# A change to a kernel

A Trainium2 kernel in Tile. Each change is traced through the code before it is run; then its result is given, and at the end why.

## The inputs

From the reference program:

~~~python
D_MODEL = 2048
BATCH = 1
SEQ = 512
DEPTH = 1
D_MIX = D_MODEL
POOL_WIDTH = D_MIX // 2
SSM_WIDTH = D_MIX - POOL_WIDTH
POOL_WINDOWS = (2, 4, 8, 16)
N_POOL_GROUPS = len(POOL_WINDOWS)
POOL_GROUP = POOL_WIDTH // N_POOL_GROUPS
SSM_GROUP = 16
N_SSM_GROUPS = SSM_WIDTH // SSM_GROUP
SSM_STATE = 64
PLE_DIM = 256
EPS = 1e-6
DT_MIN = 1e-3
DT_MAX = 1e-1
A_RE_MAX = -1e-4
HEAD_DIM = 128
N_HEADS_TOTAL = D_MODEL // HEAD_DIM
N_HEADS_A = N_HEADS_TOTAL // 2
N_HEADS_B = N_HEADS_TOTAL - N_HEADS_A
DIFF_QK_DIM = HEAD_DIM // 2
WIDTH_A = N_HEADS_A * HEAD_DIM
WIDTH_B = N_HEADS_B * HEAD_DIM
MIX_WIDTH = WIDTH_A + WIDTH_B
IN_PROJ_WIDTH = 3 * WIDTH_A + 3 * WIDTH_B
DILATED_PATTERNS = ((128, 1), (512, 4), (2048, 16))
D_FF = -(-8 * D_MODEL // (3 * 256)) * 256
ROPE_THETA = 10000.0
RMS_EPS = 1e-6
Q_BLOCK = 128
_drawn_inputs = setup_inputs
def setup_inputs(seed=0):
    out = dict(first_inputs(seed))
    for name, value in second_inputs(seed + 1).items():
        if name != "x":
            out[name + "_2"] = value
    return out
def setup_inputs(seed=0):
    import zlib
    import numpy as np
    out = dict(_drawn_inputs(seed))
    spreads = {}
    factors = {'norm_gain': 5.49,
     'pool_scale': 8.0,
     'a_re': 64.0,
     'a_im': 41.984,
     'log_dt': 42.064,
     'b_re': 59.024,
     'b_im': 59.128,
     'c_re': 59.432,
     'c_im': 58.4,
     'final_gain': 2.741,
     'g_pre_attn_2': 3.83,
     'g_out_a_2': 22.126,
     'lambda_k1_2': 4.821,
     'lambda_q2_2': 64.0,
     'lambda_k2_2': 64.0,
     'g_subln_b_2': 24.564,
     'g_post_attn_2': 10.019,
     'g_pre_ffn_2': 2.985,
     'g_post_ffn_2': 11.849,
     'w_ple_gate': 2.99}
    for name, (base, spread) in spreads.items():
        noise = np.random.default_rng([zlib.crc32(name.encode()), seed]).standard_normal(out[name].shape)
        drawn = base * np.exp(spread * noise) if base else spread * noise
        out[name] = __import__('jax').numpy.asarray(drawn.astype(out[name].dtype))
    for name, factor in factors.items():
        out[name] = (out[name] * factor).astype(out[name].dtype)
    return out
~~~

## The kernel

This version passes the check below. Parts that the changes do not touch are left out, as marked.

~~~python
import math
from contextlib import ExitStack
import numpy as np
import concourse.bass as bass
import concourse.tile as tile
from concourse import mybir
from concourse.masks import make_identity
F32 = mybir.dt.float32
F32R = mybir.dt.float32r
I32 = mybir.dt.int32
AF = mybir.ActivationFunctionType
ALU = mybir.AluOpType
MUL, ADD, SUB, MAX = ALU.mult, ALU.add, ALU.subtract, ALU.max
P = 128
S = 512
D = 2048
KT = D // P
DFF = 5632
EPS = 1e-6
MAGIC = 12582912.0
C1 = 6.28125
C2 = float(np.float32(np.round((2 * math.pi - C1) * 2.0**21) / 2.0**21))
C3 = float(np.float32(2 * math.pi - C1 - C2))
PI_LO = 3.1415925
def chunked(t):
    return t.rearrange("p (t k) -> p t k", t=8)
def natural(t):
    return t.rearrange("p (k t) -> p t k", t=8)
class Kernel:
    def __init__(self, ctx, tc, a, out):
        self.tc, self.nc, self.a, self.out = tc, tc.nc, a, out
        pool = lambda name, **kw: ctx.enter_context(tc.tile_pool(name=name, **kw))
        self.cp = pool("cp", bufs=1)
        self.wp = pool("wp", bufs=1)
        self.t4p = pool("t4p", bufs=30)
        self.t2p = pool("t2p", bufs=8)
        self.low = ExitStack()
        self.rowp = self.low.enter_context(tc.tile_pool(name="rowp", bufs=1))
        self.bigp = self.low.enter_context(tc.tile_pool(name="bigp", bufs=1))
        self.mmp = pool("mmp", bufs=5, space=bass.MemoryType.PSUM)
        self.auxp = pool("auxp", bufs=3, space=bass.MemoryType.PSUM)
# ... lines 42 to 58 left out
        wp = self.a["w_pool"].rearrange("o g c d -> (o g) c d")
# ... lines 60 to 92 left out
        self.at = self.loaded = self.halved = 0
        self.raw, self.wts = {}, {}
    NU, NS, STAY = DFF // 256, 3, 6
    def down_order(self, q):
        return range(0, DFF // P, 2) if q % 2 == 0 else range(DFF // P - 2, -1, -2)
    KP = 2
    BATCHES = (("b", 0), ("b", 1), ("a", 0), ("a", 1))
    def side(self, steps, ticks, least=1):
        steps = list(steps)
        self.sides.append([steps, max(len(steps) / ticks, least), 0])
        return self.sides[-1]
    def tick(self):
        for s in self.sides:
            s[2] += s[1]
            n = math.ceil(s[2] - 1e-9)
            for f in s[0][:n]:
                if f is not None:
                    f()
            s[0], s[2] = s[0][n:], s[2] - n
        self.sides = [s for s in self.sides if s[0]]
    def finish(self, s):
        for f in s[0]:
            if f is not None:
                f()
        s[0] = []
    @staticmethod
    def steps(g, n):
        def rest():
            for _ in g:
                pass
        return [lambda: next(g, None)] * (n - 1) + [rest]
    def name(self, s):
        self.n += 1
        return f"{s}_{self.n}"
    def pair(self, s):
        return self.t4p.tile([P, 2, S], F32R, tag="t4", name=self.name(s))
    def t4(self, s, shape, dt=F32):
        return self.t4p.tile(shape, dt, tag="t4", name=self.name(s))
    def t2(self, s, shape=(P, S)):
        return self.t2p.tile(list(shape), F32, tag="t2", name=self.name(s))
    def const(self, s, shape, dt=F32):
        return self.cp.tile(list(shape), dt, tag=s, name=self.name(s))
    def wide(self, s, shape=(P, S)):
        return self.rowp.tile(list(shape), F32, tag=s, name=self.name(s))
    def mm(self):
        return self.mmp.tile([P, S], F32, tag="mm", name=self.name("mm"))
    def aux(self, s):
        return self.auxp.tile([P, S], F32, tag="aux", name=self.name(s))
    def row(self, s):
        return self.rowp.tile([P, S], F32, tag="row", name=self.name(s))
    def dram(self, s, shape):
        return self.dp.tile(list(shape), F32, tag=s, name=s)
    def tt(self, o, x, y, op):
        self.nc.vector.tensor_tensor(o, x, y, op=op)
    def ts(self, o, x, s1, op0, s2=None, op1=None):
        if op1 is None:
            self.nc.vector.tensor_scalar(o, x, s1, None, op0=op0)
        else:
            self.nc.vector.tensor_scalar(o, x, s1, s2, op0=op0, op1=op1)
    def stt(self, o, x, s, y, op0, op1):
        self.nc.vector.scalar_tensor_tensor(o, x, s, y, op0=op0, op1=op1)
    def act(self, o, x, f, **kw):
        self.nc.scalar.activation(o, x, f, **kw)
    def split(self, pr, src):
        self.nc.scalar.copy(pr[:, 0, :], src)
        self.tt(pr[:, 1, :], src, pr[:, 0, :].bitcast(F32), SUB)
    def prefetch(self, nload, nsplit):
        while self.loaded < min(nload, len(self.pieces)):
            self.load()
        while self.halved < min(nsplit, len(self.pieces)):
            for f in self.halve_steps():
                f()
    def load(self):
        nc, KP = self.nc, self.KP
        segs, k0 = self.pieces[self.loaded]
        raw = self.wp.tile([P, KP, S], F32, tag="raw", bufs=4, name=self.name("raw"))
        o = 0
        if k0 < 0:
            v = raw.rearrange("p w (b c) -> p w b c", b=4)
            for i, (w, c0) in enumerate(segs):
                rows = lambda k: slice(k * P, k * P + P)
                nc.sync.dma_start(v[:, i, 0:2], w[rows(k0 + 8), c0:c0 + 256].rearrange("p (b c) -> p b c", b=2))
                nc.sync.dma_start(v[:, i, 3], w[rows(k0 + 16), c0:c0 + P])
                nc.sync.dma_start(v[:, i, 2], w[rows(k0 + 16), c0 + P:c0 + 256])
        else:
            for w, c0, n in segs:
                for k in self.parts(self.loaded):
                    nc.sync.dma_start(raw[:, k, o:o + n], w[(k0 + k.start) * P:(k0 + k.stop) * P, c0:c0 + n]
                                      .rearrange("(a p) n -> p a n", p=P))
                o += n
        self.raw[self.loaded] = raw
        self.loaded += 1
    def halve_steps(self):
        nc, KP, n = self.nc, self.KP, self.halved
        raw, k0 = self.raw.pop(n), self.pieces[n][1]
        self.halved += 1
        if n < len(self.pieces) - 1:
            hi = self.wp.tile([P, KP, S], F32R, tag="whi", bufs=3, name=self.name("whi"))
            lo = self.wp.tile([P, KP, S], F32R, tag="wlo", bufs=3, name=self.name("wlo"))
# ... lines 192 to 212 left out
    def halve_sums(self, n, raw, hi, lo):
        nc = self.nc
        t = self.sp.tile([P, 2, 3, P], F32, tag="T", bufs=2, name=self.name("T"))
        th, tl = (self.sp.tile([P, 2, 3, P], F32R, tag=g, bufs=3, name=self.name(g)) for g in ("thi", "tlo"))
        v, hv, lv = (x.rearrange("p w (b c) -> p w b c", b=4) for x in (raw, hi, lo))
        b = lambda i: v[:, :, i]
        def one():
            self.tt(t[:, :, 0], b(0), b(1), ADD)
            self.tt(b(1), b(1), b(2), ADD)
            nc.scalar.copy(hv, v)
        def two():
            self.tt(t[:, :, 1], t[:, :, 0], b(2), ADD)
            self.tt(t[:, :, 2], t[:, :, 1], b(3), ADD)
            nc.scalar.copy(th, t)
        self.wts[n] = (hv, lv, th, tl)
        return [one, two, lambda: self.tt(lv, v, hv.bitcast(F32), SUB), lambda: self.tt(tl, t, th.bitcast(F32), SUB)]
    def parts(self, n):
        return [slice(k, k + 1) for k in range(self.KP)] if n == 0 else [slice(0, self.KP)]
    def piece(self):
        self.prefetch(self.at + 6, self.at + 3)
        self.at += 1
        return self.wts.pop(self.at - 1)
    def gemm(self, x, tok=False, ps=None, half=None, hook=None):
        nc = self.nc
        nk = len(x)
        ps = ps or [self.mm() for _ in range(2 if tok and half is not None else 4)]
        cs = slice(0, S) if half is None else slice(half * 256, half * 256 + 256)
        def dot(i, k, a, hi, lo):
            c = slice(i * P, i * P + P)
            for j, (wt, xi) in enumerate(((hi, 0), (hi, 1), (lo, 0))):
                fl = dict(start=(k == 0 and j == 0), stop=(k == nk - 1 and j == 2))
                if tok:
                    c = slice(cs.start + i * P, cs.start + i * P + P)
                    nc.tensor.matmul(ps[i], x[k][:, xi, c], wt[:, a, :], **fl)
                else:
                    nc.tensor.matmul(ps[i][:, cs], wt[:, a, c], x[k][:, xi, cs], **fl)
        for kp in range(0, nk, self.KP):
            hi, lo = self.piece()
            if nk == self.KP:
                for i in range(4):
                    for a in range(self.KP):
                        dot(i, a, a, hi, lo)
            for a in range(self.KP):
                if hook:
                    hook(kp + a)
                if nk > self.KP:
                    for i in range(len(ps)):
                        dot(i, kp + a, a, hi, lo)
                self.tick()
        return ps
# ... lines 263 to 266 left out
        for _ in range(3):
# ... lines 268 to 275 left out
    def rsq(self, ss, n, scale=1.0 / D):
        v = self.small("rsv", 4)[:, :n]
        self.ts(v, ss, scale, MUL, EPS, ADD)
        return self.rsqrt(v, n)
    def rows(self, dst, col, n):
        ps = self.aux("rows")
        for b in range(n):
            self.nc.tensor.transpose(ps[:, b * P:(b + 1) * P], col[:, b:b + 1].to_broadcast([P, P]), self.ident)
        self.nc.vector.tensor_copy(dst, ps[:, :n * P])
    def trig(self, sn, cs, ang, shape, tag):
        t = self.t2(tag + "n", shape)
        self.ts(t, ang, 1.0 / (2 * math.pi), MUL, MAGIC, ADD)
        self.ts(t, t, MAGIC, SUB)
        r = self.t2(tag + "r", shape)
        self.stt(r, t, -C1, ang, MUL, ADD)
        self.stt(r, t, -C2, r, MUL, ADD)
        self.stt(r, t, -C3, r, MUL, ADD)
        self.ts(r, r, PI_LO, ALU.min, -PI_LO, MAX)
        self.act(sn, r, AF.Sin)
        self.stt(t, r, -1.0, r, MUL, MAX)
        self.act(cs, t, AF.Sin, scale=-1.0, bias=self.halfpi[:shape[0]])
    def exp(self, o, x, shape, tag):
        n, r, p = (self.t2(f"{tag}{q}", shape) for q in "nrp")
        b = self.t2p.tile(list(shape), I32, tag="t2", name=self.name(tag))
# ... lines 300 to 326 left out
    def load_x(self):
        self.xt = []
        for k in range(0, KT, 2):
            t = self.t4("x", [P, 2, S])
            for i in range(2):
                self.nc.sync.dma_start(t[:, i, :], self.a["xT"][(k + i) * P:(k + i + 1) * P, :])
            self.xt += [t[:, 0, :], t[:, 1, :]]
            if k < 8:
                self.prefetch(k // 2 + 1, 0)
        self.X = [None] * KT
    def scale_x(self, k):
        raw, g = self.xt[k], self.cols["norm_gain"][:, k:k + 1]
        pr = self.X[k] = self.pair("X")
        self.act(pr[:, 0, :], raw, AF.Identity, scale=g)
        self.stt(pr[:, 1, :], raw, g, pr[:, 0, :].bitcast(F32), MUL, SUB)
        if k == 0:
            self.ssx = self.wide("rxrow")
        self.sumsq(self.ssx, raw, k == 0)
    def norm_x(self):
        ps = self.aux("norm_x")
        self.colsum(ps, self.ssx)
        yield
        r1 = self.rsq(ps[:, :4], 4)
        yield
        self.r1row = self.row("r1row")
        self.rows(self.r1row, r1, 4)
    def ssm_scalars(self):
        nc, a, c = self.nc, self.a, self.const
        G = 64
        w = self.t4("ssw", [P, 14, G])
        are, aim, dt, lam, mag, ang, sn, cs, den, nre, t = (w[:, i, :] for i in range(11))
# ... lines 358 to 413 left out
    def ssm_tables(self):
        nc, a, q = self.nc, self.a, self.q
        G, N, CH = 64, 64, 16
# ... lines 417 to 444 left out
    def c_table(self, which):
        d = self.t4("d", [P, 64, 16])
        for h in range(2):
            self.nc.sync.dma_start(d[h * 64:h * 64 + 64].rearrange("p g c -> p (g c)"), self.a["cT"][which ^ h])
        neg = d if which else d[64:128]
        self.ts(neg, neg, -1.0, MUL)
        return d
    def powers(self, dst, i0, gs, m1, m2):
        ng = gs.stop - gs.start
        shp = [P, ng, 8, 16]
        tmp = self.t4("pwt", shp)
        w = lambda t: t[:, i0:i0 + 8, gs].rearrange("p i g -> p g i")[:, :, :, None].to_broadcast(shp)
        m = lambda t: t[:, gs, None, :].to_broadcast(shp)
        self.tt(dst, w(self.pr), m(m1), MUL)
        self.tt(tmp, w(self.pi), m(m2), MUL)
        self.tt(dst, dst, tmp, ADD)
    def ssm_in_steps(self, h):
        nc = self.nc
        if h == 0:
            self.XS = self.bigp.tile([P, 64, 2, 32], F32, tag="big", name="XS")
            self.U = [None] * 4
        st = [dict() for _ in range(4)]
        gs = [slice(h * 32 + j * 8, h * 32 + j * 8 + 8) for j in range(4)]
        def pw(j):
            st[j]["pw"] = self.t4("pw", [P, 8, 8, 16])
            self.powers(st[j]["pw"], 1, gs[j], self.bb1, self.bb2)
        def kk(j):
            p = st[j]["pw"]
            psk = self.aux("kk")
            for g in range(8):
                nc.tensor.matmul(psk[:, g * 16:(g + 1) * 16], p[:, g].rearrange("p i c -> p (i c)"),
                                 self.d1[:, gs[j].start + g, :], start=True, stop=True)
            self.tt(self.ksb[:, gs[j], :], psk[:, :P].rearrange("p (g c) -> p g c", g=8), self.ksb[:, gs[j], :], ADD)
            st[j]["wb"] = self.t4("wb", [P, 8, P])
        def wb(j, g4):
            ps = self.aux("wb")
            for g in range(4):
                nc.tensor.transpose(ps[:, g * P:(g + 1) * P],
                                    st[j]["pw"][:, g4 * 4 + g].rearrange("p i c -> p (i c)"), self.ident)
            nc.scalar.copy(st[j]["wb"][:, g4 * 4:g4 * 4 + 4, :], ps.rearrange("p (g m) -> p g m", g=4))
        def uu(j):
            if h == 0:
                self.U[j] = self.t4("U", [P, 2, 8, 64])
            nc.sync.dma_start(self.U[j][:, h].rearrange("p g k -> p (g k)"),
                              self.ud[h * 4 + j].rearrange("t (c n) -> (t c) n", c=16))
        def xx(j):
            ps = self.aux("xx")
            for g in range(8):
                nc.tensor.matmul(ps[:, g * 64:(g + 1) * 64], st[j]["wb"][:, g, :], self.U[j][:, h, g, :],
                                 start=True, stop=True)
            for r in range(2):
                nc.scalar.copy(self.XS[h * 64:h * 64 + 64, :, r, j * 8:j * 8 + 8].rearrange("p k g -> p g k"),
                               ps[r * 64:r * 64 + 64, :].rearrange("p (g k) -> p g k", g=8))
            st[j].clear()
# ... lines 499 to 505 left out
            def kd():
                self.kd = self.dram("kd", [2 * P - 16, 1024])
                z = self.t4("z", [P, 1024])
                nc.gpsimd.memset(z, 0.0)
                nc.gpsimd.dma_start(self.kd[P:, :], z[:P - 16, :])
                for n in range(8):
                    j, g4 = divmod(n, 2)
                    nc.gpsimd.dma_start(self.kd[:P, n * P:(n + 1) * P].rearrange("p (h n) -> p h n", h=2),
                                        self.ksb.rearrange("p (h g) c -> p h (g c)", h=2)
                                        [:, :, (j * 8 + g4 * 4) * 16:(j * 8 + g4 * 4 + 4) * 16])
            steps.append(kd)
        return steps
    def ssm_scan_steps(self):
        def step(k):
            XS = self.XS
            t0, t1 = self.small("sc0", 64, 2), self.small("sc1", 64, 2)
            t0, t1 = (t.rearrange("p (r g) -> p r g", r=2) for t in (t0, t1))
            s = XS[:, k - 1]
            self.tt(t1, s[:, ::-1, :], self.a8i, MUL)
            self.tt(t0, s, self.a8r, MUL)
            self.tt(t1, t1, XS[:, k], ADD)
            self.tt(XS[:, k], t0, t1, ADD)
        return [lambda k=k: (step(k), step(k + 1), step(k + 2)) for k in range(1, 64, 3)]
    def ssm_out_steps(self):
        nc = self.nc
        self.g = [None] * 8
        st = {}
        def init():
            self.d2 = self.c_table(1)
        def prep(j, g4):
            T = st["T", j, g4] = self.t4("T", [P, 8, 8, 16])
# ... lines 537 to 565 left out
        def fin(j, s2):
            if s2 == 0:
                st["gt", j] = self.t4("g", [P, 2, S])
            gt = [st["gt", j][:, h] for h in range(2)]
            ps = self.aux("fin")
            for b in range(4):
                nc.tensor.transpose(ps[:, b * P:(b + 1) * P], st["yv", j][:, 7 - (4 * s2 + b), :], self.ident)
            for h in range(2):
                self.act(chunked(gt[h])[:, 4 * s2:4 * s2 + 4, :],
                         ps.rearrange("p (b h k) -> p b h k", h=2, k=64)[:, :, h, :], AF.Gelu_apprx_tanh)
        def halve(f):
            self.g[f] = self.pair("g")
            self.split(self.g[f], st["gt", f % 4][:, f // 4])
# ... lines 579 to 603 left out
        st = {}
        def init():
            it = self.const("rci", [P, 16], I32)
            nc.gpsimd.iota(it, pattern=[[1, 16]], base=1, channel_multiplier=0)
            nc.vector.tensor_copy(rc, it)
            nc.vector.reciprocal(rc, rc)
        def load(f):
            st[f] = self.t2("pu")
            nc.sync.dma_start(st[f], self.pin[f * P:(f + 1) * P, :])
# ... lines 613 to 667 left out
    def w_out(self, ada):
        nc = self.nc
        self.H, self.PX = [], []
        def px(k):
            t = self.t2("p")
            nc.sync.dma_start(t, self.a["pT"][k * P:(k + 1) * P, :])
            self.PX.append(self.pair("px"))
            self.split(self.PX[k], t)
        for g in range(4):
            xs = []
            def load(f):
                xs.append(self.t2("hx"))
                nc.sync.dma_start(xs[-1], self.a["xT"][f * P:(f + 1) * P, :])
            load(4 * g)
            load(4 * g + 1)
            if g == 3:
                self.finish(ada)
                self.side([lambda k=k: px(k) for k in range(2)], 8, 0)
            ps = self.gemm(self.Y)
            for i in range(4):
# ... lines 688 to 694 left out
    def ple(self):
# ... lines 696 to 702 left out
        def evict(g, ps, pp, cs):
            sgs = [self.t2("sg") for _ in range(4)]
            for i in range(4):
                self.act(sgs[i][:, cs], ps[i][:, cs], AF.Sigmoid)
            for i in range(4):
                f = g * 4 + i
                o, sg = self.h2[f][:, cs], sgs[i]
                self.tt(sg[:, cs], pp[i][:, cs], sg[:, cs], MUL)
                self.tt(o, o, sg[:, cs], ADD)
                sq = acc[0] if f == 0 else self.t2("sq")
                self.act(sq[:, cs], o, AF.Square)
                if f == 0:
                    self.ts(acc[1][:, cs], sq[:, cs], fg2[:, f:f + 1], MUL)
                else:
                    self.tt(acc[0][:, cs], acc[0][:, cs], sq[:, cs], ADD)
                    self.stt(acc[1][:, cs], sq[:, cs], fg2[:, f:f + 1], acc[1][:, cs], MUL, ADD)
        def norm(hf):
            cs = slice(hf * 256, hf * 256 + 256)
# ... lines 721 to 726 left out
            self.ts(v[:, 0:2], v[:, 0:2], EPS, ADD)
            nc.vector.reciprocal(rv, v[:, 0:2])
            self.tt(v[:, 2:4], v[:, 2:4], rv, MUL)
            self.ts(v[:, 2:4], v[:, 2:4], EPS, ADD)
# ... lines 731 to 738 left out
        for g in range(4):
# ... lines 740 to 742 left out
            for i in range(4):
# ... lines 744 to 747 left out
                H = self.H[4 * g + i].bitcast(F32)
# ... lines 749 to 754 left out
        self.mod_begin(self.H, self.h2, self.rrow, ("final_gain", "g_pre_attn_2"), 0)
        s = self.side(self.norm_steps(norm(0), 0), 32)
        for g in (2, 3):
            evict(g, self.gemm(self.H, half=1), pps[g], slice(256, S))
        self.finish(s)
    def norm_steps(self, g, hf, lead=4):
        n = lambda: next(g, None)
        st = [None] * lead + [n, None, n, None, None, None, lambda: (n(), n())]
        return st + [lambda k=k: self.mod_step(k, hf) for k in range(KT)]
    def sumsq(self, acc, src, first, cs=slice(0, S), scale=1.0):
        if first:
            self.act(acc[:, cs], src[:, cs], AF.Square, scale=scale)
        else:
            t = self.t2("sq")
            self.act(t[:, cs], src[:, cs], AF.Square, scale=scale)
            self.tt(acc[:, cs], acc[:, cs], t[:, cs], ADD)
    def colsum(self, ps, acc, cs=slice(0, S)):
        for n, c in enumerate(range(cs.start, cs.stop, P)):
            self.nc.tensor.matmul(ps[:, n:n + 1], acc[:, c:c + P], self.ones, start=True, stop=True)
    def ada_setup(self):
        self.sc = self.const("siluc", [P, 16])
        self.tc.keep_in_program_order(self.nc.scalar.activation(self.sc, self.cols["c_2"], AF.Silu))
        self.mod = self.const("mod", [P, 96])
        q = self.quads = self.const("quads", [P, 32])
        self.tt(q, self.ident[:, 0:32], self.ident[:, 32:64], ADD)
        for b in (2, 3):
            self.tt(q, q, self.ident[:, b * 32:b * 32 + 32], ADD)
    def ada_steps(self):
        nc = self.nc
        w = self.a["w_ada_2"].rearrange("o k n -> (o k) n")
        st = {}
        def load(i):
            if i < 192 and i not in st:
                c, kp = divmod(i, 8)
                st[i] = self.t4("wa", [P, 2, S])
                ld = nc.sync.dma_start(st[i], w[kp * 256:(kp + 1) * 256, c * S:(c + 1) * S].rearrange("(a p) n -> p a n", p=P))
                if c >= 20:
                    self.tc.keep_in_program_order(ld)
        def step(c, kp):
# ... lines 794 to 796 left out
            if kp == 0:
                st["acc", c] = self.t2("ada")
            acc, t = st["acc", c], st.pop(c * 8 + kp)
            for i in range(2):
                k = 2 * kp + i
                if k == 0:
                    self.ts(acc, t[:, i, :], self.sc[:, 0:1], MUL)
                else:
                    self.stt(acc, t[:, i, :], self.sc[:, k:k + 1], acc, MUL, ADD)
        def turn(c):
            t = self.t2("adt")
            nc.vector.transpose(t, st.pop(("acc", c)))
            st["sum", c] = self.small("ada", 16, 2)
            nc.vector.tensor_reduce(st["sum", c], t.rearrange("p (b i) -> p b i", i=32), axis=mybir.AxisListType.X, op=ADD)
        def fin(c):
            ps = self.aux("fin")
            nc.tensor.matmul(ps[:32, :16], self.quads, st.pop(("sum", c)), start=True, stop=True)
            m = self.mod[:, 4 * c:4 * c + 4]
            for b in range(4):
                nc.vector.tensor_copy(m[b * 32:b * 32 + 32, :], ps[:32, :16].rearrange("p (r b) -> p b r", b=4)[:, b])
            self.tt(m, m, self.cols["b_ada_2"][:, 4 * c:4 * c + 4], ADD)
        def part(c0, c1):
            steps = []
            for c in range(c0, c1):
                for kp in range(8):
                    steps.append(lambda c=c, kp=kp: step(c, kp))
                    if kp == 1 and c > c0:
                        steps.append(lambda c=c: turn(c - 1))
                    if kp == 5 and c > c0:
                        steps.append(lambda c=c: fin(c - 1))
            return steps + [lambda: turn(c1 - 1)] + [None] * 3 + [lambda: fin(c1 - 1)]
        return part
    def mod_begin(self, dst, x, rrow, gain, i):
        co = self.const("como", [P, 16])
        self.ts(co, self.mod[:, 16 * (i + 1):16 * (i + 2)], 1.0, ADD)
        for g in gain:
            self.tt(co, co, self.cols[g], MUL)
        self.modding = (dst, x, rrow, co, self.mod[:, 16 * i:16 * (i + 1)])
    def mod_step(self, k, hf, src=None):
# ... lines 836 to 838 left out
        if src is not None:
# ... lines 840 to 843 left out
            return
        self.stt(t, x[k][:, cs], co[:, k:k + 1], rrow[:, cs], MUL, MUL)
        self.act(pr[:, 0, cs], t, AF.Identity, bias=sh[:, k:k + 1])
        self.stt(pr[:, 1, cs], t, sh[:, k:k + 1], pr[:, 0, cs].bitcast(F32), ADD, SUB)
    def attn_tables(self):
        nc, a = self.nc, self.a
        big = self.bigp.tile([P, 8, S], F32, tag="big", name="tab")
        cosA, sinA, cosB, sinB, mult, mskA, mskB, posf = (big[:, i, :] for i in range(8))
        self.tab = (cosA, sinA, cosB, sinB, mult, mskA, mskB)
        fr = self.const("freq", [P, 2])
        nc.gpsimd.dma_start(fr, a["freq"])
        pos = self.t2p.tile([P, S], I32, tag="t2", name="pos")
        nc.gpsimd.dma_start(pos, a["positions_2"].to_broadcast([P, S]))
        nc.vector.tensor_copy(posf, pos)
        for i, (cs, sn) in enumerate(((cosA, sinA), (cosB, sinB))):
            yield
# ... lines 860 to 865 left out
        yi = self.t2p.tile([P, S], I32, tag="t2", name="yi")
        nc.gpsimd.iota(yi, pattern=[[-1, S]], base=384, channel_multiplier=1)
        d = self.t2("d")
        nc.vector.tensor_copy(d, yi)
        causal, e = mskA, self.t2("e")
        self.ts(causal, d, 0.0, ALU.is_ge)
# ... lines 872 to 884 left out
    def lambdas(self):
        nc, a = self.nc, self.a
        v = self.t2("lam", [P, 4, 64])
        for i, n in enumerate(("lambda_q1_2", "lambda_k1_2", "lambda_q2_2", "lambda_k2_2")):
            nc.gpsimd.dma_start(v[:, i, :], a[n].to_broadcast([P, 64]))
        s, e = self.const("lams", [P, 2]), self.const("lame", [P, 2])
        self.tt(v[:, 0::2, :], v[:, 0::2, :], v[:, 1::2, :], MUL)
        nc.vector.tensor_reduce(s, v[:, 0::2, :], axis=mybir.AxisListType.X, op=ADD)
        self.exp(e, s, (P, 2), "elm")
        self.lam = self.const("lam", [P, 1])
# ... lines 895 to 898 left out
    def project(self, x, cs, sn, h):
        ps = self.gemm(x)
        o = self.qk()
        for i in range(4):
            self.nc.scalar.copy(o[i], ps[i])
        return o, self.rope(o, cs, sn, h)
    def qk(self):
        o = [self.t4("qk", [P, 2, S]) for _ in range(2)]
        return [o[i // 2][:, i % 2, :] for i in range(4)]
    def rope(self, o, cs, sn, h):
        def rope(i):
            u = self.t2("ru")
            for p in range(0, P, h):
                self.nc.scalar.copy(u[p:p + h], o[i][p ^ h:(p ^ h) + h])
            self.tt(u, u, sn, MUL)
            self.tt(o[i], o[i], cs, MUL)
            self.tt(o[i], o[i], u, ADD)
        return [None] + [lambda i=i: rope(i) for i in range(4)]
    def values(self, x):
        ps = self.gemm(x, tok=True)
        v = [self.t4("v", [P, 2, S]) for _ in range(2)]
        for b in range(4):
            self.nc.scalar.copy(v[b // 2][:, b % 2, :], ps[b])
        return lambda b, h: v[b // 2][:, b % 2, h * P:(h + 1) * P]
    def logits(self, qs, ks, i):
        n = (i + 1) * P
        ps = [self.aux("logits") for _ in qs]
        step = 256 if len(qs) == 2 else n
        for c in range(0, n, step):
            cs = slice(c, min(c + step, n))
            for p, q, k in zip(ps, qs, ks):
                self.nc.tensor.matmul(p[:, cs], q[:, i * P:n], k[:, cs], start=True, stop=True)
        return ps
    def probs(self, ps, i, msk, scale, den=None):
        nc = self.nc
        n = (i + 1) * P
        p, m = self.t2("p", [P, n]), self.small("m")
        nc.vector.tensor_tensor_reduce(p, ps[:, :n], msk[:, 384 - i * P:], scale=1.0, scalar=-3e38,
                                       op0=ADD, op1=MAX, accum_out=m)
        self.ts(m, m, -scale, MUL)
        kw = {} if den is None else dict(accum_out=den)
        self.act(p, p, AF.Exp, scale=scale, bias=m, **kw)
        return p
    def small(self, s, n=1, bufs=8):
        return self.cp.tile([P, n], F32, tag="sm" + s, bufs=bufs, name=self.name(s))
    def head_steps(self, kind, qs, ks, v, h, gain, f):
        nc = self.nc
        mult, mskA, mskB = self.tab[4:]
        st = {}
        def scores(i):
# ... lines 949 to 951 left out
            if kind == "a":
                p = self.probs(self.logits(qs, ks, i)[0], i, mskA, 128.0**-0.5)
                nc.vector.tensor_tensor_reduce(p, p, mult[:, 384 - i * P:], scale=1.0, scalar=0.0,
                                               op0=MUL, op1=ADD, accum_out=den)
            else:
# ... lines 957 to 959 left out
                p1 = self.probs(ps[1], i, mskB, 64.0**-0.5, d1)
                nc.vector.reciprocal(d1, d1)
                self.tt(d1, d1, den, MUL)
                self.ts(d1, d1, self.lam, MUL, -1.0, MUL)
                self.stt(p, p1, d1, p, MUL, ADD)
            st["p", i] = p
        def turn(i):
            p = st.pop(("p", i))
            pt = self.aux("turn")
            for b in range(i + 1):
                nc.tensor.transpose(pt[:, b * P:(b + 1) * P], p[:, b * P:(b + 1) * P], self.ident)
            st["pT", i] = self.t2("pT", [P, (i + 1) * P])
            nc.scalar.copy(st["pT", i], pt[:, :(i + 1) * P])
        def mix(i):
            pT = st.pop(("pT", i))
            po = self.aux("mix")
            for b in range(i + 1):
                nc.tensor.matmul(po[:, :P], pT[:, b * P:(b + 1) * P], v(b, h), start=(b == 0), stop=(b == i))
            nc.vector.tensor_copy(st["os"][:, i * P:(i + 1) * P], po[:, :P])
            junk = self.t2("oq", [P, P])
            self.act(junk, po[:, :P], AF.Square, accum_out=st["ss"][:, i:i + 1])
            if i < 3:
                return
            den, ss, os = st["den"], st["ss"], st["os"]
            nc.vector.reciprocal(den, den)
            self.tt(ss, ss, den, MUL)
            self.tt(ss, ss, den, MUL)
            r = self.rsq(ss, 4, scale=1.0 / P)
            fc = self.small("f", 4)
            self.tt(fc, r, den, MUL)
            for i in range(4):
                self.ts(os[:, i * P:(i + 1) * P], os[:, i * P:(i + 1) * P], fc[:, i:i + 1], MUL)
        def last():
            os, pm = st["os"], self.aux("last")
            for i in range(4):
                nc.tensor.transpose(pm[:, i * P:(i + 1) * P], os[:, i * P:(i + 1) * P], self.ident)
            mx = self.t2("mx")
            self.ts(mx, pm, gain, MUL)
            if self.keep:
                self.M[f] = self.pair("M")
                self.split(self.M[f], mx)
            else:
                nc.sync.dma_start(self.mixd[f * P:(f + 1) * P, :], mx)
        b = lambda g, i: lambda: g(i)
        return [(b(scores, i), b(turn, i), b(mix, i)) for i in range(4)], last
    def attn_steps(self, kind, b, heads, q, k, v):
        units = []
        for h in heads:
            if kind == "b":
                two = lambda t: [t[h][:64], t[h][64:]]
                u, last = self.head_steps("b", two(q), two(k), v, h, self.gsub, 8 + b * 4 + h)
            else:
                u, last = self.head_steps("a", [q[h]], [k[h]], v, h, self.cols["g_out_a_2"], b * 4 + h)
            units += [(*x, last if i == 3 else None) for i, x in enumerate(u)]
        steps = []
        for n in range(len(units) + 6):
            for back, which in ((0, 0), (1, 1), (2, 2), (6, 3)):
                if 0 <= n - back < len(units) and units[n - back][which]:
                    steps.append(units[n - back][which])
        return steps[:-1] + [None] * 6 + steps[-1:]
    def attention(self):
        nc = self.nc
        cosA, sinA, cosB, sinB = self.tab[:4]
        self.mixd, self.x1d = self.dram("mixd", [D, S]), self.dram("x1d", [S, D])
        self.order = [b * 4 + h + (8 if kind == "b" else 0) for kind, b in self.BATCHES for h in range(4)]
        self.M = [None] * KT
        self.keep = False
        x, fg = self.H, self.cols["final_gain"]
        def x1(f):
            t = self.t2("x1")
            self.stt(t, self.h2[f], fg[:, f:f + 1], self.rxrow, MUL, MUL)
            u = self.t2("x1t")
            nc.vector.transpose(u, t)
            for b in range(4):
                nc.gpsimd.dma_start(self.x1d[:, f * P + b * 32:f * P + b * 32 + 32].rearrange("(c p) i -> p c i", p=32),
                                  u[b * 32:b * 32 + 32, :].rearrange("p (c i) -> p c i", i=32))
        def load(f):
            t = self.t2("ml")
            nc.sync.dma_start(t, self.mixd[f * P:(f + 1) * P, :])
            self.M[f] = self.pair("M")
            self.split(self.M[f], t)
        s = self.side(self.norm_steps(self.norm1(1), 1), 32)
        q, k = self.qk(), self.qk()
        for hf in range(2):
            cs = slice(hf * 256, hf * 256 + 256)
            for o in (q, k):
                ps = self.gemm(x, half=hf)
                for i in range(4):
                    nc.scalar.copy(o[i][:, cs], ps[i][:, cs])
            if hf == 0:
                self.finish(s)
        self.side([None] * 14 + [lambda f=f: x1(f) for f in range(KT)], 60, 0)
        self.adas = self.side(self.ada(12, 20), 165, 0)
        s = None
        for n, (kind, b) in enumerate(self.BATCHES):
            t = (cosB, sinB, 32) if kind == "b" else (cosA, sinA, 64)
            if n == 3:
                break
            if n == 0:
                self.side(self.rope(q, *t) + self.rope(k, *t), 10)
            else:
                q, r = self.project(x, *t)
                self.side(r, 10)
                k, r = self.project(x, *t)
                self.side(r, 10)
            v = self.values(x)
            if s:
                self.finish(s)
            s = self.side(self.attn_steps(kind, b, range(4), q, k, v), (47, 47, 31)[n])
        v = self.values(x)
        qk, r = self.project(x, *t)
        self.finish(s)
        self.keep = True
        self.side([None] * 2 + [lambda f=f: load(f) for f in self.order[:12]], 14)
        s = self.side(r + self.attn_steps(kind, b, (0, 1), qk[:2], qk[2:], v), 16)
        qk, r = self.project(x, *t)
        self.finish(s)
        self.side(r + [None] * 6 + self.attn_steps(kind, b, (2, 3), [0, 0] + qk[:2], [0, 0] + qk[2:], v), 13)
        self.modding = self.H = None
    def w_out2(self):
        nc, tc = self.nc, self.tc
        M = Lazy(self.M, self.order)
        co = self.const("cogt", [P, 16])
        self.tt(co, self.mod[:, 32:48], self.cols["g_post_attn_2"], MUL)
        corow = [self.row("rrow")] + [self.wide(s) for s in ("rxrow", "acc1", "acc2")]
        self.side([None] * 2 + [lambda g=g: self.rows(corow[g], co[:, 4 * g:4 * g + 4], 4) for g in range(4)], 12)
        x = [[self.t4("mo", [P, 2, S]) for _ in range(2)] for _ in range(4)]
        mo = lambda b, g: x[b][g // 2][:, g % 2, :]
        ss = self.ss = self.const("ssf", [P, 2, 4, 4])
        self.x2d = self.dram("x2d", [S, D])
        def evict(g, ps, b0):
            for i, p in enumerate(ps):
                self.act(self.t2("sq"), p, AF.Square, accum_out=ss[:, 0, b0 + i, g:g + 1])
                self.tt(mo(b0 + i, g), p, corow[g], MUL)
        def root(n, b0, st):
            v = self.small("w2s", 2, 2)
            nc.vector.tensor_reduce(v, ss[:, n, b0:b0 + 2], axis=mybir.AxisListType.X, op=ADD)
            st[n] = self.rsq(v, 2)
        def load(b, g, st):
            st[b, g] = self.t2("xr")
            nc.gpsimd.dma_start(st[b, g], self.x1d[b * P:(b + 1) * P, g * S:(g + 1) * S])
        def add(b, g, st):
            o = mo(b, g)
            self.stt(o, o, st[0][:, b % 2:b % 2 + 1], st.pop((b, g)), MUL, ADD)
            self.act(self.t2("sq"), o, AF.Square, accum_out=ss[:, 1, b, g:g + 1])
            nc.gpsimd.dma_start(self.x2d[b * P:(b + 1) * P, g * S:(g + 1) * S], o)
        def normed(g, b0, st):
            st["n", g] = [self.t2("xn") for _ in range(2)]
            for i in range(2):
                self.ts(st["n", g][i], mo(b0 + i, g), st[1][:, i:i + 1], MUL)
        def turn(g, st):
            n = st.pop(("n", g))
            st["t"] = [self.aux("turn") for _ in range(2)]
            for i in range(4):
                for b in range(2):
                    nc.tensor.transpose(st["t"][i // 2][:, (i % 2 * 2 + b) * P:(i % 2 * 2 + b + 1) * P],
                                        n[b][:, i * P:i * P + P], self.ident)
        def mod(k, hf, st):
            i = k % 4
            self.mod_step(k, hf, st["t"][i // 2][:, i % 2 * 256:i % 2 * 256 + 256])
            st["done"] = k
        def chain(hf):
            b0, st = 2 * hf, {"done": -1}
            units = [(b0 + i, g) for g in range(4) for i in range(2)]
            steps = [lambda: [load(*u, st) for u in units[:3]], None, lambda: root(0, b0, st), None]
            for n, u in enumerate(units):
                steps.append(lambda n=n, u=u: (add(*u, st), n < 5 and load(*units[n + 3], st)))
            steps += [None, lambda: root(1, b0, st), None, lambda: normed(0, b0, st), None, None, None]
            for g in range(4):
                steps += [lambda g=g: (turn(g, st), g < 3 and normed(g + 1, b0, st)), None]
                steps += [lambda k=k: mod(k, hf, st) for k in range(4 * g, 4 * g + 4)]
            s = self.side(steps, len(steps))
            def until(k):
                while st["done"] < k:
                    f = s[0].pop(0)
                    if f:
                        f()
            return until
        for g in range(4):
            evict(g, self.gemm(M, tok=True, half=None if g < 2 else 0), 0)
        self.finish(self.adas)
        F = self.M
        self.mod_begin(F, None, None, ("g_pre_ffn_2",), 3)
        self.us = [self.dram(f"us{n}", [256, S]) for n in range(self.NU)]
        def halves():
            for hf in range(2):
                hook = chain(hf)
                for n in range(2):
                    if hf == 0:
                        evict(n + 2, self.gemm(M, tok=True, half=1), 2)
                    else:
                        self.up(n, self.gemm(F, half=0, hook=hook0 if n == 0 else None), slice(0, 256))
                hook0 = hook
            self.low.close()
            self.F, self.M = F, None
            if self.NS < self.NU:
                self.sp = self.ctx.enter_context(tc.tile_pool(name="sp", bufs=1, reuse_waits="tile"))
                self.C = [None] * 8
                self.side([None] * 10 + [x for k in range(4) for x in (lambda k=k: self.sums(k), *[None] * 4)], 32)
            for n in range(2):
                self.up(n, self.gemm(F, half=1, hook=hook if n == 0 else None), slice(256, S))
        halves()
        for n in range(2, self.NS):
            hook = None
            if n == self.NS - 1 < self.NU - 1:
                hook = lambda k: self.sums(k // 2 + 1) if k in (6, 8, 10, 12) else None
            self.up(n, self.gemm(F, hook=hook))
    def up(self, n, ps, cs=slice(0, S)):
        for i in range(2):
            t = self.t2("u")
            self.act(t[:, cs], ps[i][:, cs], AF.Silu)
            self.tt(t[:, cs], t[:, cs], ps[2 + i][:, cs], MUL)
            self.nc.gpsimd.dma_start(self.us[n][i * P:(i + 1) * P, cs], t[:, cs])
    def sums(self, k):
        nc = self.nc
        A, B = self.F[k], self.F[k + 8]
        x, y = self.t2("sa"), self.t2("sb")
        for t, pr in ((x, A), (y, B)):
            v = pr.bitcast(F32)
            self.tt(t, v[:, 0, :], v[:, 1, :], ADD)
        s, r = self.t2("s12", (P, 2, 256)), self.t2("s34", (P, 2, 256))
        self.tt(s[:, 0], y[:, 256:], x[:, 256:], SUB)
        self.tt(s[:, 1], s[:, 0], x[:, :256], ADD)
        self.tt(r[:, 0], x[:, :256], x[:, 256:], SUB)
        self.tt(r[:, 1], s[:, 1], y[:, :256], SUB)
        s12 = self.t4("s12", [P, 2, 2, 256], F32R)
# ... lines 1186 to 1197 left out
    RIGHT = ((0, 0), (1, 1), (0, 3), (0, 1), (1, 0), (0, 2), (1, 2))
    def seven(self, n, todo, after):
# ... lines 1200 to 1212 left out
        def fin(j, tile, half):
            o = out[j]
            self.act(o[:, 0], o[:, 0], AF.Silu)
            self.tt(o[:, 0], o[:, 0], o[:, 1], MUL)
            nc.gpsimd.dma_start(self.us[n][tile * P:(tile + 1) * P, half * 256:half * 256 + 256], o[:, 0])
        rest = [ev[6], lambda: fin(0, 0, 0), lambda: fin(1, 1, 1), lambda: fin(2, 1, 0),
                lambda: fin(3, 0, 1)]
        for k in range(8):
            W = self.take()
            steps = self.ahead() + [lambda: None] * 4
            plan = {0: steps[0], 1: steps[1], 3: steps[2], 5: steps[3]}
            for j, (part, slot) in enumerate(self.RIGHT):
# ... lines 1225 to 1235 left out
                if todo and (k > 0 or j > 0):
                    todo.pop(0)()
            for f in after.get(k, ()):
                f()
            self.tick()
        return rest
    def take(self):
        while self.halved <= self.at:
            self.prefetch(0, self.halved + 1)
        self.at += 1
        return self.wts.pop(self.at - 1)
    def ahead(self):
        self.prefetch(self.at + 5, 0)
        return self.halve_steps() if self.halved < self.at + 2 else []
    def ffn(self):
# ... lines 1251 to 1256 left out
        NU, R = self.NU, self.STAY
        def fetch(nload, nsplit):
            while ready[0] < min(nload, len(order)):
                i = ready[0]
                if i < NU or i % NU >= R:
                    u = order[i][1]
                    raws[i] = [self.t2("ur") for _ in range(2)]
                    for j in range(2):
                        self.tc.keep_in_program_order(
                            nc.sync.dma_start(raws[i][j], self.us[u][j * P:(j + 1) * P, :]))
                ready[0] += 1
            while ready[1] < min(nsplit, len(order)):
                i = ready[1]
                if i in raws:
                    us[i] = [self.pair("u") for _ in range(2)]
                    for pr, src in zip(us[i], raws.pop(i)):
                        self.split(pr, src)
                else:
# ... lines 1275 to 1287 left out
        def gain():
            co = self.const("cogf", [P, 16])
            self.tt(co, self.mod[:, 80:96], self.cols["g_post_ffn_2"], MUL)
            self.G = [self.t4("G", [P, 2, S]) for _ in range(2)]
            for q in range(4):
                self.rows(self.G[q // 2][:, q % 2], co[:, 4 * q:4 * q + 4], 4)
                yield
        ss = self.ss[:, 0]
        def square(b, q):
            junk = self.t2("fq")
            self.act(junk, fv(b, q), AF.Square, accum_out=ss[:, b, q:q + 1])
        def scale(b, q):
            self.tt(fv(b, q), fv(b, q), self.G[q // 2][:, q % 2], MUL)
        def x2_load(b):
            x2[b] = [self.t4("x2", [P, 2, S]) for _ in range(2)]
            for h in range(2):
                self.tc.keep_in_program_order(
                    nc.sync.dma_start(x2[b][h].rearrange("p a n -> p (a n)"),
                                      self.x2d[b * P:(b + 1) * P, h * 1024:h * 1024 + 1024]))
        ada = self.side([None] * 4 + self.ada(20, 24), 80)
        i = 0
        for q in range(4):
# ... lines 1310 to 1314 left out
            if q == 3:
                self.side([lambda b=b: x2_load(b) for b in range(4)], 20, 0)
            for n in range(NU - tail):
                fetch(i + 4, i + 2)
                hi, lo = self.piece()
                u, k0 = us.pop(i) if i % NU < NU - R or q == 3 else us[i], order[i][1]
                for a in range(2):
                    for b in range(4):
# ... lines 1323 to 1329 left out
            for b in range(4):
                nc.vector.tensor_copy(fv(b, q), ps[b])
            self.side([None] * 2 + [lambda b=b, q=q: square(b, q) for b in range(4)], 12)
            if q == 1:
                self.finish(ada)
                self.side(self.steps(gain(), 5) + [lambda b=b, q=q: scale(b, q) for q in range(2) for b in range(4)], 30)
            if q == 2:
                self.side([None] * 4 + [lambda b=b: scale(b, 2) for b in range(4)], 20)
        fetch(i + 4, i + 4)
        w = [self.piece() for _ in range(4)]
        u = [us.pop(i + n) for n in range(4)]
        for b in range(4):
            for n in range(4):
# ... lines 1343 to 1349 left out
            s1 = self.small("s", 1)
            nc.vector.tensor_reduce(s1, ss[:, b], axis=mybir.AxisListType.X, op=ADD)
            r = self.rsq(s1, 1)
            for h in range(2):
                self.stt(x2[b][h], f[2 * b + h], r, x2[b][h], MUL, ADD)
                nc.sync.dma_start(out[b * P:(b + 1) * P, h * 1024:h * 1024 + 1024], x2[b][h].rearrange("p a n -> p (a n)"))
INS = [
    "w_in", "w_pool", "log_dt", "d_skip", "w_glu", "w_out", "w_ple", "w_ple_gate", "positions_2", "w_ada_2",
# ... lines 1358 to 1360 left out
VECS = [
# ... lines 1362 to 1364 left out
def layouts(a):
    r = {n: a[n] for n in INS}
    r["xT"] = a["x"][0].reshape(64, 8, D).transpose(2, 1, 0).reshape(D, S)
    r["pT"] = a["p"][0, 0].T
    r["vecs"] = np.concatenate([a[n].reshape(-1, P) for n, _ in VECS]).T
    r["aT"] = np.stack([a["a_re"][0].T, a["a_im"][0].T])
    r["bT"] = np.stack([a[n][0].transpose(1, 0, 2).reshape(64, 1024) for n in ("b_re", "b_im")])
    r["cT"] = np.stack([a[n][0].transpose(2, 0, 1).reshape(64, 1024) for n in ("c_re", "c_im")])
    r["freq"] = frequencies()
    return {n: np.ascontiguousarray(v) for n, v in r.items()}
def frequencies():
    e = np.arange(P)
    f = [np.float32(10000.0) ** (-(e % h).astype(np.float32) / np.float32(h)) for h in (64, 32)]
    return np.stack(f, axis=1).astype(np.float32)
def body(ctx, tc, a, out, dbg=None):
    K = Kernel(ctx, tc, a, out)
    K.dbg = dbg
    with tc.manual_schedule(engines=ORDERED):
        blocks(K, a, dbg)
ORDERED = {mybir.EngineType.PE}
class Lazy:
    def __init__(self, tiles, order):
        self.tiles, self.order = tiles, order
    def __len__(self):
        return len(self.order)
    def __getitem__(self, k):
        return self.tiles[self.order[k]]
def blocks(K, a, dbg):
    K.setup()
    K.load_x()
    with K.tc.manual_schedule(engines={mybir.EngineType.Activation, mybir.EngineType.DVE}):
# ... lines 1396 to 1399 left out
        K.scale_x(3)
    K.ud = [K.dram(f"ud{f}", [8, 16 * 512]) for f in range(8)]
    def put(f, t, src):
        K.tt(t, src, K.r1row, MUL)
        K.nc.sync.dma_start(K.ud[f].rearrange("t (p k) -> p t k", k=64), chunked(t))
    norm = K.norm_x()
    s = K.side([None] * 5 + K.steps(K.ssm_scalars(), 7), 16)
    ps = K.gemm(K.X, hook=lambda k: K.scale_x(k + 4) if k + 4 < KT else None)
    first = [K.t2("u") for _ in range(4)]
    for i in range(4):
        K.nc.scalar.copy(first[i], ps[i])
    K.finish(s)
    out, halve = K.ssm_out_steps()
    n1 = lambda: next(norm, None)
    K.side([None, n1, None, n1] + [None] * 6 + [n1] + [lambda i=i: put(i, first[i], first[i]) for i in range(4)], 15)
    ssm = K.side([None] + K.steps(K.ssm_tables(), 5) + [None] * 4 + K.ssm_in_steps(0) + K.ssm_in_steps(1)
                 + out[:1] + K.ssm_scan_steps() + [None] * 9 + out[1:], 108)
    ps = K.gemm(K.X)
    for i in range(4):
        put(4 + i, K.t2("u"), ps[i])
    K.pin, K.pgate, K.sgate = (K.dram(n, [1024, S]) for n in ("pin", "pgate", "sgate"))
    K.ada_setup()
    K.ada = K.ada_steps()
    ada = K.ada(0, 5)
    ada = K.side(ada[:24] + [None] * 28 + ada[24:], 96, 0)
    K.gates(0, K.pin)
    K.gates(1, K.pgate)
    K.gates(2, K.sgate)
    K.finish(ssm)
    K.finish(ada)
    for f in halve:
        f()
    K.side(K.pool_steps(), 30)
    K.glu()
    K.w_pool()
    K.side([None] * 24 + [x for f in K.steps(K.attn_tables(), 7) for x in (f, None, None, None, None)], 90)
    ada = K.side(K.ada(5, 9), 48, 0)
    K.w_out(ada)
    ada = K.side(K.ada(9, 12), 60, 0)
    K.ple()
    K.finish(ada)
    K.attention()
    K.w_out2()
    K.ffn()
def kernel(**inputs):
    import concourse.bacc as bacc
    from concourse.bass_utils import run_bass_kernel_spmd
    nc = bacc.Bacc("TRN2", target_bir_lowering=False, num_devices=1)
    arrays, aps = {}, {}
    for n, v in layouts({n: np.asarray(v) for n, v in inputs.items()}).items():
        arrays[f"in_{n}_dram"] = v
        aps[n] = nc.dram_tensor(f"in_{n}_dram", v.shape, mybir.dt.from_np(v.dtype), kind="ExternalInput").ap()
    out = nc.dram_tensor("out_0_dram", (1, S, D), F32, kind="ExternalOutput").ap()
    with tile.TileContext(nc) as tc, ExitStack() as ctx:
        body(ctx, tc, aps, out)
    return run_bass_kernel_spmd(nc, [arrays], core_ids=[0]).results[0]["out_0_dram"]
~~~

## The check

Each version is built for the chip and then run in the instruction-level simulator with its race detector on. The run must end, and the outputs must be finite and agree with the reference within bounds. A version can fail by a data race, a semaphore race, a deadlock, NaN or inf, wrong values, a read of memory that it has not written, or a refusal by the build. The simulator fills memory that was never written with NaN and refuses most reads of bytes that still belong to an earlier tile. Tile gives a tile its slot at its first write; tiles of one tag take their slots in the order in which the code first writes them, while other ready work may be reordered; a deadlock over slots is found when the kernel is built.

## Change 1, to the kernel above

~~~diff
--- before.py
+++ after.py
@@ -1025,14 +1025,21 @@
         self.M = [None] * KT
         self.keep = False
         x, fg = self.H, self.cols["final_gain"]
+        self.x1f = self.dram("x1f", [D, S])
+        turned = {}
         def x1(f):
             t = self.t2("x1")
             self.stt(t, self.h2[f], fg[:, f:f + 1], self.rxrow, MUL, MUL)
+            nc.sync.dma_start(self.x1f[f * P:(f + 1) * P, :], t)
+        def back(f):
+            turned[f] = self.t2("x1")
+            nc.sync.dma_start(turned[f], self.x1f[f * P:(f + 1) * P, :])
+        def turn(f):
             u = self.t2("x1t")
-            nc.vector.transpose(u, t)
+            nc.vector.transpose(u, turned.pop(f))
             for b in range(4):
                 nc.gpsimd.dma_start(self.x1d[:, f * P + b * 32:f * P + b * 32 + 32].rearrange("(c p) i -> p c i", p=32),
-                                  u[b * 32:b * 32 + 32, :].rearrange("p (c i) -> p c i", i=32))
+                                    u[b * 32:b * 32 + 32, :].rearrange("p (c i) -> p c i", i=32))
         def load(f):
             t = self.t2("ml")
             nc.sync.dma_start(t, self.mixd[f * P:(f + 1) * P, :])
@@ -1048,7 +1055,9 @@
                     nc.scalar.copy(o[i][:, cs], ps[i][:, cs])
             if hf == 0:
                 self.finish(s)
-        self.side([None] * 14 + [lambda f=f: x1(f) for f in range(KT)], 60, 0)
+        self.side([lambda f=f: x1(f) for f in range(KT)], 40)
+        self.x1s = self.side([None] * 44 + [x for f in range(KT) for x in (lambda f=f: back(f), None, lambda f=f: turn(f),
+                                                                          *[None] * 4)], 156)
         self.adas = self.side(self.ada(12, 20), 165, 0)
         s = None
         for n, (kind, b) in enumerate(self.BATCHES):
@@ -1137,6 +1146,8 @@
             return until
         for g in range(4):
             evict(g, self.gemm(M, tok=True, half=None if g < 2 else 0), 0)
+            if g == 0:
+                self.finish(self.x1s)
         self.finish(self.adas)
         F = self.M
         self.mod_begin(F, None, None, ("g_pre_ffn_2",), 3)
~~~

### Trace

1. The diff by hunk.
 - Hunk 1a adds DRAM tile `x1f` [2048, 512] F32 under its own tag, and a dict `turned`.
 - Hunk 1b: `x1(f)` now ends by storing its t2 tile to rows f·128 of `x1f`, from the sync queue.
 - Hunk 1c: `back(f)` loads those rows into a new t2 tile. `turn(f)` pops that tile, transposes it on VectorE into t2 `x1t`, and stores it to `x1d` as before (only indentation differs in the last line).
 - Hunk 2: one side list becomes two, `x1` over 40 ticks and `self.x1s` of 44 empty steps plus 16 × 7 steps over 156 ticks.
 - Hunk 3: `self.finish(self.x1s)` is added in `w_out2` after the first evict.

2. `x1f`. `self.dram("x1f", [D, S])` has the shape of `mixd`, created two lines above, and a name used nowhere else in the printed code. `back(f)` reads `self.x1f[f * P:(f + 1) * P, :]`, exactly the 128 rows that `x1(f)` writes. All 16 row blocks cover 0..2047, so no bound is passed. Both sides are F32 with 512 columns, so the sync DMA neither casts nor transposes.

3. Is each row block written before it is read, in code order? `side` takes `least=1`, so the x1 list runs at max(16/40, 1) = 1 step per tick: x1(0) at tick 1, x1(7) at tick 8, x1(15) at tick 16. The `x1s` list has 44 + 112 = 156 steps over 156 ticks, rate 1: back(0) is index 44, tick 45; turn(0) tick 47; back(7) tick 94; back(15) index 149, tick 150; turn(15) index 151, tick 152. Every store is traced at least 44 ticks before its load.

 The Trainium skill's DMA page states that two DMAs on one queue are not ordered and that the dependent one needs a wait on the first one's completion semaphore. Here both touch a tile of the DRAM pool, so the read-after-write is a tracked dependency and the wait is generated. `mixd` makes the same trip in this function, written in `last` and read in `load`.

4. Are there enough ticks, and is `x1d` complete before its reader? After the lists are created the gemms are: n=0 values (16 ticks), n=1 two projects and values (48), n=2 the same (48), then values, project, project (48). That is 160 ticks, more than the 156 needed. The list is therefore empty when `w_out2` starts, and `finish(self.x1s)` finds `s[0]` empty; `tick` updates the same list object, so nothing runs twice. `chain` reads `self.x1d[b * P:(b + 1) * P, ...]` only from `halves()`, after all four evicts, so every gpsimd store was traced earlier.

5. The closures. In `x for f in range(KT) for x in (lambda f=f: back(f), None, lambda f=f: turn(f), ...)` each lambda binds its own f. `turned.pop(f)` follows `back(f)` by two steps, so the key exists. `back` and `turn` are locals of `attention`; the `turn` of `head_steps` and the loop name `back` in `attn_steps` are in other functions.

6. `x1` moves earlier: formerly 30 steps at 0.5 per tick, so x1(0) came at tick 29; now it comes at tick 1. Are its inputs ready? It reads `self.h2[f]`, `fg` and `self.rxrow`. `self.finish(s)` after hf 0 runs all remaining norm steps before either side list is made. The body that writes `rxrow` is left out. Of the printed code between tick 1 and tick 29, ropes, ada steps, values and b-head steps write neither `h2` nor `rxrow`; the next printed user of tag `rxrow` is `corow` in `w_out2`. The old and new reads therefore see the same bytes, and `h2` is released earlier, which only eases the t4 tag.

7. The values. `stt` makes h2·gain·rxrow in F32, DRAM returns the same bits, and `nc.vector.transpose(u, ...)` is applied to the same [128, 512] F32 contents. The Trainium skill's VectorE page gives 32×32 blocks for this transpose, and the stores still use `u[b * 32:b * 32 + 32, :]` with the pattern `(c p) i -> p c i`. `x1d` thus receives what it received before. Both operands are whole 128-partition SBUF tiles, so no quadrant or bank question comes up.

8. The new hold on tag t2, 8 slots. Formerly t and u lived within one step; now `turned[f]` stays live for two ticks while other t2 tiles are first written, and its release needs u, which is a later t2 tile. Can this close a cycle?
 - Printed holders with kind b running: p(n) and p1(n) inside scores, p(n−1) until its turn, pT(n−2) until its mix: 4. The ada accumulator adds 1, or 2 briefly; then `turned` 1. That is at most 7.
 - At an ada `turn`: p(n), p(n−1), pT, two accumulators, adt and turned, also 7. At the x1 `turn`: those three, two accumulators, turned and u, 7.

9. The allocation of `st["os"]` is left out (partly left out: scores). If it were t2, it would be first written in mix(0) and held until `last`, so at most two heads overlap. The tightest place is worked out for that case. The ada list has 83 steps over 165 ticks; two accumulators overlap around ticks 56–60, 76–80 and 96–100. Back(5) falls at tick 80, just before the ada `turn` of that tick. The b1 list is 58 steps over 47 ticks from tick 65 and has done 19 steps by tick 79: p(7), p(6), pT(5) and two os are live.
 - With two accumulators and turned, that makes 8, and adt would be the ninth. Does everything wait? No: p(6) is released by its transposes into PSUM (`nc.tensor.transpose(pt[...], p[...])`), and these need no t2 tile. pT(5) is likewise released by the matmuls of mix(5) into `po`. Both can run ahead of adt, so slots come free.
 - The other coincidence, tick 59 with back(2), meets steps 52 and 53 of the b0 list, which are among its final empty steps. Even on that unseen assumption no cycle follows from printed lines.

10. Later phases. In the last batch kind a holds a single p per unit, and `load` uses t2 `ml` only until its split. Turned adds 1 again; the sum stays below the b case. In `w_out2`, turned is already empty, so the load and `xn` tiles see no new holder.

11. Engines and queues. The new loads and stores are on sync, whose order is not pinned: `ORDERED` names only PE, and `keep_in_program_order` binds ada loads only for c ≥ 20, outside ada(12, 20). A back load waiting for a slot is therefore not forced ahead of the weight loads. The t2 slot of x1's tile is reused only after its DMA has read it, which is a tracked release.

12. Weighing. Nothing traced fails: the data path is the same, and every read follows its write. The riskiest new access is `back(f)` holding a t2 slot until `turn(f)`; it is closed by the transposes and mixes that free p and pT without a new t2 tile. What remains uncertain is the unseen allocation in scores, where a slot deadlock would show. The forecast is a pass.

Verdict before the run: it passes the check (chance of passing: 79 in 100).

### Result

The version passed the check. It also gave the right result on a Trainium2 chip.

## Why change 1 passed

A near version deadlocked:

~~~text
DeadlockException: Deadlock detected!
Tile oq_1603_9788 (needed by I-9789, InstActivation from kernel.py::155) is waiting for a slot of tag 't2' of pool 't2p' (bufs=8); all of that tag's slots are held by ada_1553_9594, os_1566_9636, pT_1598_9762, p_1591_9729, x1t_1548_9572, x1t_1549_9573, x1t_1550_9574, x1t_1551_9575.
Tile turn_1613_9849 (needed by I-9850, InstMatmult from kernel.py::970) is waiting for a slot of tag 'aux' of pool 'auxp' (bufs=3); all of that tag's slots are held by logits_1605_9791, logits_1606_9792, mix_1602_9785.
[cut]
~~~

From that version to this one (the hunks that bear on the fault; 2 others are left out):

~~~diff
--- before.py
+++ after.py
@@ -1026,18 +1026,19 @@
         self.keep = False
         x, fg = self.H, self.cols["final_gain"]
-        turned = []
+        self.x1f = self.dram("x1f", [D, S])
+        turned = {}
         def x1(f):
             t = self.t2("x1")
             self.stt(t, self.h2[f], fg[:, f:f + 1], self.rxrow, MUL, MUL)
-            if f % 4 == 0:
-                turned[:] = [self.t2("x1t", [P, 4, 4, 32]) for _ in range(4)]
-            for c in range(4):
-                nc.vector.transpose(turned[c][:, :, f % 4, :], t[:, c * P:c * P + P].rearrange("p (c i) -> p c i", i=32))
-            if f % 4 == 3:
-                for c in range(4):
-                    for b in range(4):
-                        nc.gpsimd.dma_start(self.x1d[c * P:c * P + P, f // 4 * S + b * P:f // 4 * S + b * P + P]
-                                            .rearrange("(c p) i -> p c i", p=32),
-                                            turned[c][b * 32:b * 32 + 32].rearrange("p c f i -> p c (f i)"))
+            nc.sync.dma_start(self.x1f[f * P:(f + 1) * P, :], t)
+        def back(f):
+            turned[f] = self.t2("x1")
+            nc.sync.dma_start(turned[f], self.x1f[f * P:(f + 1) * P, :])
+        def turn(f):
+            u = self.t2("x1t")
+            nc.vector.transpose(u, turned.pop(f))
+            for b in range(4):
+                nc.gpsimd.dma_start(self.x1d[:, f * P + b * 32:f * P + b * 32 + 32].rearrange("(c p) i -> p c i", p=32),
+                                    u[b * 32:b * 32 + 32, :].rearrange("p (c i) -> p c i", i=32))
         def load(f):
             t = self.t2("ml")
@@ -1055,5 +1056,7 @@
             if hf == 0:
                 self.finish(s)
-        self.side([None] * 6 + [lambda f=f: x1(f) for f in range(KT)], 52, 0)
+        self.side([lambda f=f: x1(f) for f in range(KT)], 40)
+        self.x1s = self.side([None] * 44 + [x for f in range(KT) for x in (lambda f=f: back(f), None, lambda f=f: turn(f),
+                                                                          *[None] * 4)], 156)
         self.adas = self.side(self.ada(12, 20), 165, 0)
         s = None
~~~

The risk is tag t2, 8 slots, shared by the x1 work, the ada accumulators and the heads. The near version did `turned[:] = [self.t2("x1t", [P, 4, 4, 32]) for _ in range(4)]` at `f % 4 == 0` and stored only at `f % 4 == 3`. At 22 steps over 52 ticks, the first group spans ticks 15 to 22. To finish it, each later `x1` must first write another t2 tile `t`, and tiles of one tag are first written in code order.

The message shows the jam: four `x1t`, `ada`, `os`, `pT` and `p` fill t2, so `oq` in `mix` waits. Its PSUM tile `mix_1602` and two logits tiles hold all three aux slots, so `turn_1613` cannot start. Likely the remaining `x1` steps that would release the `x1t` tiles stand behind `oq` in tag order; the cut message does not print that link.

Here `x1` ends in `nc.sync.dma_start(self.x1f[f * P:(f + 1) * P, :], t)`, which frees `t` without another t2 tile. `turn` needs just one more, `u`. Only one slot is held across ticks, for two ticks, where the near version held four from tick 15 to tick 22. Its release still needs `u`, a later t2 tile, so the ring is made less likely rather than impossible; the pass shows that it does not close here. The deciding rule is first-write order within a tag, with the code's `bufs=8` and `bufs=3`; the message shows the slots full.

The trace in hindsight. Step 12 named the right risk, the t2 hold of `back(f)`; step 9 decided it.
Step 8 is false in "That is at most 7": the message lists `os` among t2 holders, and step 9 itself reaches 8 with two of them. It also omits `oq`, printed in `mix`, and `ru`, the t2 tile of each `rope`, which run beside the b heads.
Step 2 is wrong in a detail: `mixd` is created five lines above `x1f`, not two; nothing rests on it.
Step 9's "Does everything wait? No" rests on p and pT being freed without t2. It leaves out that turn and mix need aux, three slots, and that `po` is released only after `oq`, a t2 tile. The near message is that coupling, so the argument was too weak, though its ticks and step counts recount correctly.
Steps 6 and 9 rested on left-out lines. The pass settles the slot doubt for this build.

To carry over. When a change keeps tiles of a shared tag live across side steps, count every holder at the tightest tick and check whether releasing them needs a later tile of that tag, including through a second pool such as PSUM whose tiles wait on that tag.
